# A change to a kernel

A Trainium2 kernel in raw Bass. Each change is traced through the code before it is run; then its result is given, and at the end why.

## The inputs

From the reference program:

~~~python
D_MODEL = 1024
BATCH = 1
SEQ = 256
DEPTH = 1
RET_HEADS = 4
RET_QK_DIM = 128
RET_V_DIM = 256
RET_CHUNK = 128
ROPE_BASE = 10000.0
MOBA_HEADS = 8
MOBA_HEAD_DIM = 128
MOBA_BLOCK = 256
MOBA_TOPK = 3
MOBA_Q_CHUNK = 16
D_FF = 2816
CONV_WIDTH = 3
NORM_EPS = 1e-6
RET_QK = RET_HEADS * RET_QK_DIM
RET_V = RET_HEADS * RET_V_DIM
MOBA_W = MOBA_HEADS * MOBA_HEAD_DIM
IN_SPLITS = (RET_QK, RET_QK, RET_V, RET_V, MOBA_W, MOBA_W, MOBA_W)
D_IN = RET_QK * 2 + RET_V * 2 + MOBA_W * 3
kernel_name = "hybrid_retention_moba_convffn"
_drawn_inputs = setup_inputs
def setup_inputs(seed: int = 0) -> dict:
    key = jax.random.key(seed)
    ks = jax.random.split(key, 18)
    f32 = jnp.float32
    def nrm(k, shape, fan_in):
        return jax.random.normal(k, shape, f32) * (fan_in ** -0.5)
    def gain(k, shape):
        return 1.0 + 0.02 * jax.random.normal(k, shape, f32)
    def small(k, shape):
        return 0.02 * jax.random.normal(k, shape, f32)
    L = DEPTH
    return {
        "x": jax.random.normal(ks[0], (BATCH, SEQ, D_MODEL), f32),
        "attn_norm": gain(ks[1], (L, D_MODEL)),
        "w_in": nrm(ks[2], (L, D_MODEL, D_IN), D_MODEL),
        "ret_norm_gain": gain(ks[3], (L, RET_V)),
        "ret_norm_bias": small(ks[4], (L, RET_V)),
        "moba_q_gain": gain(ks[5], (L, MOBA_HEAD_DIM)),
        "moba_k_gain": gain(ks[6], (L, MOBA_HEAD_DIM)),
        "w_ret_o": nrm(ks[7], (L, RET_V, D_MODEL), RET_V),
        "w_moba_o": nrm(ks[8], (L, MOBA_W, D_MODEL), MOBA_W),
        "w_gate": nrm(ks[9], (L, D_MODEL, 2 * D_MODEL), D_MODEL),
        "b_gate": small(ks[10], (L, 2 * D_MODEL)),
        "w_out": nrm(ks[11], (L, D_MODEL, D_MODEL), D_MODEL),
        "ffn_norm": gain(ks[12], (L, D_MODEL)),
        "w_up": nrm(ks[13], (L, D_MODEL, 2 * D_FF), D_MODEL),
        "conv_w": nrm(ks[14], (L, CONV_WIDTH, 2 * D_FF), CONV_WIDTH),
        "conv_b": small(ks[15], (L, 2 * D_FF)),
        "w_down": nrm(ks[16], (L, D_FF, D_MODEL), D_FF),
    }
def setup_inputs(seed=0):
    import zlib
    import numpy as np
    out = dict(_drawn_inputs(seed))
    spreads = {}
    factors = {'attn_norm': 3.532,
     'ret_norm_gain': 8.0,
     'ret_norm_bias': 8.0,
     'moba_q_gain': 8.0,
     'moba_k_gain': 8.0,
     'b_gate': 8.0,
     'ffn_norm': 12.365,
     'conv_b': 12.013}
    for name, (base, spread) in spreads.items():
        noise = np.random.default_rng([zlib.crc32(name.encode()), seed]).standard_normal(out[name].shape)
        drawn = base * np.exp(spread * noise) if base else spread * noise
        out[name] = __import__('jax').numpy.asarray(drawn.astype(out[name].dtype))
    for name, factor in factors.items():
        out[name] = (out[name] * factor).astype(out[name].dtype)
    return out
~~~

## The kernel

This version passes the check below. Parts that the changes do not touch are left out, as marked.

~~~python
import math
import numpy as np
import concourse.bass as bass
from concourse import mybir
from contextlib import ExitStack
P = 128
SEQ, D = 256, 1024
NT = SEQ // P
KT = D // P
RET_HEADS, RET_QK, RET_V = 4, 128, 256
MOBA_HEADS, HEAD = 8, 128
D_FF = 2816
EPS = 1e-6
BLOCK_COLS = 512
HALF_ELEMS = 2048
SLOTS = 4
# ... lines 17 to 23 left out
MASKED = -3.0e38
(V_R0, V_R1, Q_R, K_R, G_R0, G_R1, Q_M0, Q_M1, K_M0, K_M1, V_M0, V_M1,
 GATE_R0, GATE_R1, RET_O0, RET_O1, GATE_M0, GATE_M1, MOBA_O0, MOBA_O1,
 OUT0, OUT1, UP0) = range(23)
TOKEN_BLOCKS = (V_R0, V_R1, Q_M0, Q_M1, K_M0, K_M1, V_M0, V_M1, OUT0, OUT1, UP0)
DOWN_FIRST_HALF = 2 * (UP0 + UP_BLOCKS)
# ... lines 30 to 37 stand in the diff
def unit(name, j):
    return UNITS[name][0] + j
COL_Q_GAIN, COL_K_GAIN, COL_RET_GAIN, COL_RET_BIAS, COL_GATE_BIAS, COL_CONV = 0, 1, 2, 10, 18, 34
CONV_COLS = 16 * UP_BLOCKS
COLS = COL_CONV + CONV_COLS
# ... lines 43 to 48 stand in the diff
    out_view = out.rearrange("(t p) d -> p t d", p=P)
    with ExitStack() as ctx:
        def sb(name, shape, dt=f32):
            return ctx.enter_context(nc.sbuf_tensor(name, shape, dt))
        def sem(name):
            return ctx.enter_context(nc.semaphore(name))
        raw = [sb(f"w_raw{r}", [P, HALF_ELEMS]) for r in range(SLOTS)]
# ... lines 56 to 77 left out
        area = sb("area", [P, 8192])
# ... lines 79 to 81 left out
        ys = sb("ys", [P, 2048])
        ident = sb("ident", [P, P])
        mask = sb("mask", [P, 2 * P])
        col = sb("col", [P, COLS])
        cos_t = area[:, 0:256]
        sin_t = area[:, 256:512]
        rotary = area[:, 0:512]
        decay = area[:, 512:2048]
        ret_t = area[:, 0:2048].rearrange("p (k s) -> p k s", k=KT)
        gates = area[:, 0:2048].rearrange("p (k s) -> p k s", k=KT)
        qr_t = area[:, 2048:3072].rearrange("p (h s) -> p h s", h=RET_HEADS)
        kr_t = area[:, 3072:4096].rearrange("p (h s) -> p h s", h=RET_HEADS)
        v_r = [part[:, KT:2 * KT, :].rearrange("p (t h) d -> p t h d", t=NT) for part in (a_hi, a_lo)]
        ret_p = [part[:, 0:6, :].rearrange("p k s -> p (k s)").rearrange("p (h s) -> p h s", h=RET_HEADS)
                 for part in (a_hi, a_lo)]
        qm_t = area[:, 2048:4096].rearrange("p (h s) -> p h s", h=MOBA_HEADS)
        km_t = area[:, 4096:6144].rearrange("p (h s) -> p h s", h=MOBA_HEADS)
        g_t = area[:, 6144:8192].rearrange("p (k s) -> p k s", k=KT)
        v_m = area[:, 6144:8192].rearrange("p (t d) -> p t d", t=NT)
        probs_t = area[:, 2048:5120].rearrange("p (h s) -> p h s", h=MOBA_HEADS)
        gain_row = area[:, 5120:6144]
        PAD = 2
        u_in = area[:, 0:2 * 4 * (PAD + SEQ)].rearrange("p (b m s) -> p b m s", b=2, m=4)
        conv = area[:, 2064:2064 + 2048].rearrange("p (b m s) -> p b m s", b=2, m=4)
# ... lines 106 to 109 left out
        prod = area[:, 6144:7168].rearrange("p (b m s) -> p b m s", b=2, m=2)
        x_tok = xs[:, :].rearrange("p (t d) -> p t d", t=NT)
        x_t = xs[:, :].rearrange("p (k s) -> p k s", k=KT)
        hn_t = area[:, 2048:4096].rearrange("p (k s) -> p k s", k=KT)
        y_tok = ys[:, :].rearrange("p (t d) -> p t d", t=NT)
        qn = xs[:, :].rearrange("p (b t d) -> p b t d", b=2, t=NT)
        ret_probs = xs[:, 0:1536].rearrange("p (h s) -> p h s", h=4)
# ... lines 117 to 122 stand in the diff
        x_chan_loaded = [sem(f"x_chan_loaded{c}") for c in range(len(X_PIECES))]
        xg_hi_ready = sem("xg_hi_ready")
        xg_lo_ready = sem("xg_lo_ready")
        hn_ready = sem("hn_ready")
        warm_done = sem("warm_done")
        hi_ready = sem("hi_ready")
        lo_ready = sem("lo_ready")
# ... lines 130 to 133 left out
        unit_made = sem("unit_made")
        unit_read = [sem(f"unit_read{k}") for k in range(4)]
        x_loaded = [sem(f"x_loaded{t}") for t in range(NT)]
        ident_loaded = sem("ident_loaded")
        rotary_loaded = sem("rotary_loaded")
        tables_loaded = sem("tables_loaded")
# ... lines 140 to 142 left out
        sums_x = [sem(f"sums_x{t}") for t in range(NT)]
# ... lines 144 to 174 left out
        conv_gate_done = sem("conv_gate_done")
        silu_done = sem("silu_done")
        prod_ready = sem("prod_ready")
        a_hi_ready = sem("a_hi_ready")
        a_split = sem("a_split")
        piece_summed = sem("piece_summed")
# ... lines 181 to 186 stand in the diff
            return bank[4 + u % 4]
        def wait_unit_read(eng, u):
            eng.wait_ge(unit_read[u % 4], u // 4 + 1)
        def wait_bank_read(eng, b, j):
            eng.wait_ge(bank_read[b % 2], 2 * (b // 2) + j + 1)
        def block_bank(b, j):
            return bank[2 * (b % 2) + j]
        def w_parts(n, r=None):
            r = n % SLOTS if r is None else r
# ... lines 196 to 203 left out
        def _(sp):
            def load_quarters(r, q0, q1, done):
                part = weights[r, 32 * q0:32 * q1, :].rearrange("g (s c) -> (g s) c", c=512 * (q1 - q0))
                sp.dma_start(raw[r][:, 512 * q0:512 * q1], part).then_inc(done, 16)
            def load_x_chan(c, piece):
                k0, k1 = X_PIECES[c]
                a, z = 2 * KT + SEQ * k0 if k0 else 0, 2 * KT + SEQ * k1
                sp.dma_start(x_head[:, a:z], piece).then_inc(x_chan_loaded[c], 16)
# ... lines 212 to 217 left out
            load_quarters(0, 3, 4, raw_loaded[0])
            load_x_chan(3, x_chan3)
            for r in range(1, SLOTS):
                load_quarters(r, 0, 2, raw_start[r + 2])
                load_quarters(r, 2, 4, raw_loaded[r])
                if r == 2:
                    for t in range(NT):
                        sp.dma_start(y_tok[:, t, :], x_view[:, t, :]).then_inc(x_loaded[t], 16)
            sp.dma_start(ident[:, :], ident_in).then_inc(ident_loaded, 16)
            for r in range(SLOTS):
                sp.wait_ge(lo_ready, r + 1)
                sp.dma_start(raw[r][:, :], weights[SLOTS + r]).then_inc(raw_loaded[r], 16)
                if r == 0:
                    sp.dma_start(rotary, rotary_in).then_inc(rotary_loaded, 16)
                if r == SLOTS - 1:
# ... lines 233 to 240 stand in the diff
            for n in range(SLOTS * (ROUNDS + 1), HALVES):
                sp.wait_ge(lo_ready, n - SLOTS + 1)
                sp.dma_start(raw[n % SLOTS][:, :], weights[n]).then_inc(raw_loaded[n % SLOTS], 16)
            for q, (t, c0, c1) in enumerate(OUT_PIECES):
                sp.wait_ge(out_ready, q + 1)
                sp.dma_start(out_view[:, t, c0:c1], y_tok[:, t, c0:c1]).then_inc(stored, 16)
            sp.wait_ge(stored, 16 * len(OUT_PIECES))
        @block.gpsimd
        def _(pool):
            done = [0]
            def step(ins):
                done[0] += 1
                ins.then_inc(pool_step, 1)
                pool.wait_ge(pool_step, done[0])
# ... lines 255 to 260 stand in the diff
                pool.wait_ge(sums_x[t], 1)
                inv_sqrt(inv_x[:, t:t + 1], ss_x[:, t:t + 1], 1.0 / D, 1).then_inc(inv_x_ready, 1)
            pool.wait_ge(gn_stats_ready, 1)
            inv_sqrt(gn_rstd[:, :], gn_mv[:, :, 1], 1.0, 8).then_inc(gn_rstd_ready, 1)
# ... lines 265 to 270 stand in the diff
            for t in range(NT):
                pool.wait_ge(sums_x2, 2 * t + 1)
                step(nc.gpsimd.tensor_scalar(inv_x2[:, t:t + 1], ss_x2[:, 2 * t:2 * t + 1], 1.0 / D, EPS,
                                             ALU.mult, ALU.add))
                pool.wait_ge(sums_x2, 2 * t + 2)
                step(nc.gpsimd.tensor_scalar(inv_x2[:, t:t + 1], ss_x2[:, 2 * t + 1:2 * t + 2], 1.0 / D,
                                             inv_x2[:, t:t + 1], ALU.mult, ALU.add))
# ... lines 278 to 280 left out
        def _(pe):
# ... lines 282 to 285 left out
            def start_unit(name, j):
                u = unit(name, j)
                if u >= 4:
                    wait_unit_read(pe, u - 4)
                return ubank(u)
            def token_half(out_banks, n, tiles, first, last):
                hi, lo = (w.rearrange("p (k c) -> p k c", k=4) for w in w_parts(n))
                for kk, t in [(kk, t) for kk in range(4) for t in range(NT)]:
                    k = tiles[kk]
                    s_hi, s_lo = (part[:, k, P * t:P * t + P] for part in (h_hi, h_lo))
# ... lines 296 to 300 left out
            def first_half(b, h):
                n = 2 * b + h
                out_banks = [block_bank(b, t)[:, :] for t in range(NT)]
                hi, lo = (w.rearrange("p (k c) -> p k c", k=4) for w in w_parts(n))
                for kk in range(4):
# ... lines 306 to 309 left out
                    for t in range(NT):
# ... lines 311 to 313 left out
                    for t in range(NT):
# ... lines 315 to 317 left out
                    else:
                        pe.wait_ge(lo_ready, n + 1)
                    for t in range(NT):
# ... lines 321 to 323 left out
            def token_block(b):
                for h in range(2):
                    n = 2 * b + h
                    pe.wait_ge(lo_ready, n + 1)
                    if h == 0:
                        wait_bank_free(b)
                    token_half([block_bank(b, t) for t in range(NT)], n, range(4 * h, 4 * h + 4), h == 0, h == 1)\
# ... lines 331 to 342 left out
            def channel_block(b, r_hi, r_lo, between=None):
                for h in range(2):
                    n = 2 * b + h
                    pe.wait_ge(lo_ready, n + 1)
# ... lines 347 to 350 left out
                    channel_half([block_bank(b, 0), block_bank(b, 1)], n, n % SLOTS, r_hi, r_lo, h)\
                        .then_inc(half_used, 1)
                    if h == 0 and between:
                        between()
            def transposes(name, j, pieces):
                o = start_unit(name, j)
# ... lines 357 to 366 stand in the diff
            def keep_warm(count):
                for _ in range(count):
                    ins = mm(bank[7][:, :].rearrange("p (b c) -> p b c", b=4), zeros, zeros_4, start=True, stop=True)
                return ins
            keep_warm(WARM_UP).then_inc(warm_done, 1)
            def inv_rows():
                pe.wait_ge(ident_loaded, 16)
                pe.wait_ge(inv_x_ready, NT)
                o = start_unit("inv_row", 0)
                for t in range(NT):
                    ins = mm(o[:, P * t:P * t + P], inv_x[:, t:t + 1].broadcast_to([P, P]), ident[:, :],
                             start=(t == 0), stop=(t == NT - 1))
                ins.then_inc(unit_made, 1)
            def tail_ret_scores():
                for h in range(RET_HEADS):
                    if h == 0:
                        pe.wait_ge(rot_ready, 4)
                    o = start_unit("ret_scores", h)
                    mm(o[:, 0:SEQ], kr_t[:, h, 0:P], qr_t[:, h, :], start=True, stop=False)
                    mm(o[:, SEQ:SEQ + P], kr_t[:, h, P:SEQ], qr_t[:, h, P:SEQ], start=False, stop=True)\
                        .then_inc(unit_made, 1)
# ... lines 388 to 392 left out
            def tail_ret_out():
                wait_bank_read(pe, V_R0, 1)
                wait_bank_read(pe, V_R1, 1)
                for h in range(RET_HEADS):
                    pe.wait_ge(ret_p_split, h + 1)
                    o = start_unit("ret_out", h)
                    v0, v1 = ([part[:, t, h, :] for part in v_r] for t in range(NT))
                    p0, p1, p2 = ([part[:, h, P * c:P * c + P] for part in ret_p] for c in range(3))
                    split_product(o[:, 0:RET_V], p0, v0, True, False)
                    split_product(o[:, RET_V:2 * RET_V], p1, v0, False, False)
                    split_product(o[:, RET_V:2 * RET_V], p2, v1, False, True).then_inc(unit_made, 1)
            def tail_ret_transpose(g):
                for j in range(2):
                    i = 2 * g + j
                    wait_unit_read(pe, unit("ret_out", i))
                    transposes(f"ret_t{g}", j,
                               [y_tok[:, t, P * k:P * k + P] for k in (2 * i, 2 * i + 1) for t in range(NT)])
            def tail_scores(g):
# ... lines 411 to 418 stand in the diff
                        .then_inc(unit_made, 1)
            def tail_probs(g):
                for j in range(4):
                    pe.wait_ge(probs_ready, 4 * g + j + 1)
                    transposes(f"probs{g}", j, [probs[g][:, j, P * c:P * c + P] for c in range(3)])
            def tail_moba_out(g):
                if g == 0:
                    wait_bank_read(pe, V_M0, 1)
                    wait_bank_read(pe, V_M1, 1)
                for j in range(2):
                    o = start_unit(f"moba_out{g}", j)
                    for i in range(2):
                        h = 4 * g + 2 * j + i
                        wait_unit_read(pe, unit(f"probs{g}", 2 * j + i))
                        v0, v1 = (v_m[:, t, HEAD * h:HEAD * h + HEAD] for t in range(NT))
# ... lines 434 to 436 left out
                    ins.then_inc(unit_made, 1)
# ... lines 438 to 442 left out
            channel_block(Q_R, xg_hi, xg_lo)
            channel_block(K_R, xg_hi, xg_lo)
            channel_block(G_R0, h_hi, h_lo)
            tail_ret_scores()
            channel_block(G_R1, h_hi, h_lo)
# ... lines 448 to 462 stand in the diff
            tail_scores(1)
            channel_block(GATE_R1, h_hi, h_lo)
            tail_probs(0)
            pe.wait_ge(ret_split, 4)
            channel_block(RET_O0, a_hi, a_lo, lambda: tail_moba_out(0))
# ... lines 468 to 471 left out
            wait_unit_read(pe, unit("moba_out1", 1))
            channel_block(MOBA_O0, a_hi[:, KT:2 * KT], a_lo[:, KT:2 * KT])
            channel_block(MOBA_O1, a_hi[:, KT:2 * KT], a_lo[:, KT:2 * KT])
            def one_tile(o, n, t, kh, first, last, after=None):
                hi, lo = (w.rearrange("p (k c) -> p k c", k=4) for w in w_parts(n))
                for kk in range(4):
                    k = 4 * kh + kk
                    s_hi, s_lo = (part[:, k, P * t:P * t + P] for part in (h_hi, h_lo))
# ... lines 480 to 492 left out
            for t in range(NT):
                for q in range(4):
                    n, kh, c = 2 * OUT0 + q, q // 2, q % 2
                    if t == 0:
                        pe.wait_ge(lo_ready, n + 1)
# ... lines 498 to 503 left out
                    elif t == 1:
# ... lines 505 to 507 left out
            for t in range(NT):
                wait_bank_read(pe, OUT0, t)
                o = block_bank(UP0, t)
                for h in range(2):
                    n = 2 * UP0 + h
                    pe.wait_ge(lo_ready, n + 1)
                    wait_unit_read(pe, unit(f"h2_t{t}", h))
# ... lines 515 to 518 left out
                    elif t == 1:
                        ins.then_inc(half_used, 1)
            def up_half(b, n, free, slot, jj, h):
                pe.wait_ge(lo_ready, n + 1)
# ... lines 523 to 530 left out
            with pe.Fori(1, UP_BLOCKS // 2) as i:
# ... lines 532 to 536 left out
            for j in range(DOWN_HALVES):
                n = DOWN_FIRST_HALF + j
                pe.wait_ge(lo_ready, n + 1)
# ... lines 540 to 557 left out
                for kk, t in [(kk, t) for kk in range(2) for t in range(NT)]:
# ... lines 559 to 568 left out
        def _(act):
            A = nc.scalar.activation
            nc.scalar.preload_act_table(ACT.Square)
            def split(n, r=None, count=None):
                r = n % SLOTS if r is None else r
                act.wait_ge(raw_loaded[r], 16 * (n // SLOTS + 1) if count is None else count)
                if not isinstance(n, int) or n >= SLOTS:
                    act.wait_ge(half_used, n - (SLOTS - 1))
                A(w_parts(n, r)[0], raw[r][:, :], ACT.Copy).then_inc(hi_ready, 1)
            def split_quarter(n, q):
                if q == (2 if n else 3):
                    act.wait_ge(raw_loaded[n], 16)
                elif q == 0 or n == 0:
                    act.wait_ge(raw_start[n + 2 if n else q], 16)
                c = slice(512 * q, 512 * q + 512)
                A(w_parts(n)[0][:, c], raw[n][:, c], ACT.Copy).then_inc(piece_hi, 1)
            def xg_high(k):
                A(xg_hi[:, k, :], x_t[:, k, :], ACT.Identity, scale=gain_col[:, k:k + 1]).then_inc(xg_hi_ready, 1)
# ... lines 587 to 593 left out
            for t, scratch in enumerate((square_out, square_out2)):
                act.wait_ge(x_loaded[t], 16)
                A(scratch, y_tok[:, t, :], ACT.Square, accum_out=ss_x[:, t:t + 1]).then_inc(sums_x[t], 1)
            for q in range(4):
                split_quarter(3, q)
            def copy_block(b, dst):
                for t in range(NT):
                    act.wait_ge(half_used, 2 * b + 2)
                    A(dst(t), block_bank(b, t)[:, :], ACT.Copy).then_inc(bank_read[b % 2], 1)
            def ret_values_high(b):
                for t in range(NT):
# ... lines 605 to 607 left out
                    A(v_r[0][:, t, h:h + 2, :], block_bank(b, t)[:, :].rearrange("p (h d) -> p h d", h=2), ACT.Identity,
                      scale=inv_x[:, t:t + 1]).then_inc(v_hi_ready, 1)
            def ret_probs_high():
                for h in range(RET_HEADS):
                    wait_unit_read(act, unit("ret_scores", h))
                    A(ret_p[0][:, h, :], ret_probs[:, h, :], ACT.Copy).then_inc(ret_p_hi_ready, 1)
            def h_high():
                for kh in range(2):
                    k = slice(4 * kh, 4 * kh + 4)
                    if kh == 0:
                        act.wait_ge(hn_ready, 1)
# ... lines 619 to 631 stand in the diff
                    k = 4 * (b - G_R0) + 2 * j
                    A(g_t[:, k:k + 2, :], block_bank(b, j)[:, :].rearrange("p (m s) -> p m s", m=2), ACT.Silu)\
                        .then_inc(bank_read[b % 2], 1)
            def square_heads(b):
                act.wait_ge(half_used, 2 * b + 2)
                if b > Q_M0:
                    act.wait_ge(sums_qk, 2 * (b - Q_M0))
                for t in range(NT):
                    for h in range(4):
                        ins = A(discard[:, 4 * t + h, :], block_bank(b, t)[:, HEAD * h:HEAD * h + HEAD], ACT.Square,
                                accum_out=ss_qk[:, b - Q_M0, 4 * t + h:4 * t + h + 1])
                    ins.then_inc(sums_qk, 1)
            def sigmoid_gates(b, first, bias):
                act.wait_ge(half_used, 2 * b + 2)
                for j in range(2):
                    if first == GATE_M0:
                        wait_bank_read(act, RET_O1, 1)
                    for i in range(2):
                        k = 4 * (b - first) + 2 * j + i
                        c = COL_GATE_BIAS + bias + k
                        ins = A(gates[:, k, :], block_bank(b, j)[:, SEQ * i:SEQ * i + SEQ], ACT.Sigmoid,
                                bias=col[:, c:c + 1])
                    ins.then_inc(bank_read[b % 2], 1)
            def ret_read(g):
                for j in range(2):
                    u = unit(f"ret_t{g}", j)
                    act.wait_ge(unit_made, u + 1)
                    for i in range(2):
                        k = 4 * g + 2 * j + i
                        ins = A(ret_t[:, k, :], ubank(u)[:, SEQ * i:SEQ * i + SEQ], ACT.Identity,
                                scale=col[:, COL_RET_GAIN + k:COL_RET_GAIN + k + 1],
                                bias=col[:, COL_RET_BIAS + k:COL_RET_BIAS + k + 1])
                    ins.then_inc(unit_read[u % 4], 1)
                for j in range(2 * g, 2 * g + 2):
                    act.wait_ge(ret_gated, j + 1)
                    A(a_hi[:, 2 * j:2 * j + 2, :], ret_t[:, 2 * j:2 * j + 2, :], ACT.Copy).then_inc(ret_hi_ready, 1)
            def exps(g):
                act.wait_ge(neg_max_ready, g + 1)
                for j in range(4):
                    for c, (lo_c, hi_c) in enumerate(((0, P), (P, P + SEQ))):
                        i = 8 * g + 2 * j + c
                        ins = A(probs[g][:, j, lo_c:hi_c], probs[g][:, j, lo_c:hi_c], ACT.Exp, scale=QK_SCALE,
                                bias=neg_max[:, i:i + 1], accum_out=row_sum[:, i:i + 1])
                ins.then_inc(exp_done, 1)
            def probs_read(g):
                for j in range(4):
                    u = unit(f"probs{g}", j)
                    act.wait_ge(unit_made, u + 1)
                    A(probs_t[:, 4 * g + j, :], ubank(u)[:, 0:3 * P], ACT.Copy).then_inc(unit_read[u % 4], 1)
            def attn_read(g):
                for j in range(2):
                    u = unit(f"moba_out{g}", j)
                    k = KT + 4 * g + 2 * j
                    act.wait_ge(unit_made, u + 1)
                    A(a_hi[:, k:k + 2, :], ubank(u)[:, :].rearrange("p (m s) -> p m s", m=2), ACT.Copy)\
                        .then_inc(attn_hi_ready, 1)
            def merged_high(b):
                for j in range(2):
                    i = 2 * (b - MOBA_O0) + j
                    act.wait_ge(merged_ready, i + 1)
                    A(h_hi[:, 2 * i:2 * i + 2, :], merged[:, 2 * i:2 * i + 2, :], ACT.Copy).then_inc(merged_hi_ready, 1)
            def square_x2(t, c):
                wait_bank_read(act, OUT0 + c, t)
                A(y_tok[:, t, 512 * c:512 * c + 512], x_tok[:, t, 512 * c:512 * c + 512], ACT.Square,
                  accum_out=ss_x2[:, 2 * t + c:2 * t + c + 1]).then_inc(sums_x2, 1)
            def h2_high(t):
                for kh in range(2):
                    u = unit(f"h2_t{t}", kh)
                    act.wait_ge(unit_made, u + 1)
                    A(h_hi[:, 4 * kh:4 * kh + 4, P * t:P * t + P],
                      ubank(u)[:, :].rearrange("p (k s) -> p k s", k=4), ACT.Copy).then_inc(h2_hi_ready, 1)
            def up_tok_read(t):
                if t == 0:
                    act.wait_ge(up_summed, 1)
                else:
                    act.wait_ge(half_used, 2 * UP0 + 2)
                A(y_tok[:, t, 0:512], block_bank(UP0, t)[:, :], ACT.Copy).then_inc(up_tok_ready, 1)
            first = {
# ... lines 710 to 721 stand in the diff
                GATE_M0: lambda: sigmoid_gates(GATE_M0, GATE_M0, KT),
                GATE_M1: lambda: sigmoid_gates(GATE_M1, GATE_M0, KT),
                MOBA_O0: lambda: merged_high(MOBA_O0), MOBA_O1: lambda: merged_high(MOBA_O1),
            }
            second = {
                V_R0: lambda: ret_values_high(V_R0), V_R1: h_high, G_R0: ret_probs_high,
                Q_M1: lambda: ret_read(0), K_M0: lambda: ret_read(1),
                V_M1: lambda: exps(0),
# ... lines 730 to 752 left out
            def up_read(jj, used, conv_before, read, conv_col):
# ... lines 754 to 756 left out
                for j in range(2):
                    A(u_in[:, jj, 2 * j:2 * j + 2, PAD:PAD + SEQ],
                      bank[2 * jj + j][:, :].rearrange("p (m s) -> p m s", m=2), ACT.Copy)
                    for i in range(2):
                        m = 2 * j + i
                        ins = A(conv[:, jj, m, :], bank[2 * jj + j][:, SEQ * i:SEQ * i + SEQ], ACT.Identity,
                                scale=conv_col(4 * m + 2), bias=conv_col(4 * m + 3))
                    ins.then_inc(bank_read[jj], 1)
                up_silu(jj, read)
            def up_silu(jj, read):
                act.wait_ge(conv_gate_done, read)
                A(conv[:, jj, 0:2, :], conv[:, jj, 0:2, :], ACT.Silu).then_inc(silu_done, 1)
            def up_high(jj, k, ready):
                act.wait_ge(prod_ready, ready)
                A(a_hi[:, k, :], prod[:, jj, :, :], ACT.Copy).then_inc(a_hi_ready, 1)
            def up_chan_read():
                for t in range(NT):
# ... lines 774 to 776 left out
                    u = unit("up_chan", t)
                    act.wait_ge(unit_made, u + 1)
                    A(u_in[:, 0, :, PAD + P * t:PAD + P * t + P], ubank(u)[:, :].rearrange("p (m s) -> p m s", m=4),
                      ACT.Copy).then_inc(up_in_ready, 1)
                act.wait_ge(up_in_ready, NT)
                for j in range(2):
                    for m in (2 * j, 2 * j + 1):
                        c = COL_CONV + 4 * m
                        ins = A(conv[:, 0, m, :], u_in[:, 0, m, PAD:PAD + SEQ], ACT.Identity,
                                scale=col[:, c + 2:c + 3], bias=col[:, c + 3:c + 4])
# ... lines 787 to 791 left out
            up_read(1, 2 * UP0 + 4, None, 2, lambda c: col[:, COL_CONV + 16 + c:COL_CONV + 16 + c + 1])
# ... lines 793 to 795 left out
            with act.Fori(1, UP_BLOCKS // 2) as i:
                for jj in range(2):
                    up_read(jj, i * 4 + (2 * UP0 + 2 * jj + 2), i * 2 + (jj - 1),
                            i * 2 + (jj + 1), lambda c: col[:, bass.ds(i * 32 + (COL_CONV + 16 * jj + c), 1)])
                    r = 2 * jj
                    split(i * 4 + (2 * UP0 + 4 + r), r, i * 16 + 16 * ((2 * UP0 + 4) // SLOTS + 1))
                    up_high(jj, bass.ds(i * 4 + 2 * jj, 2), i * 2 + (jj + 1))
                    r = 2 * jj + 1
                    split(i * 4 + (2 * UP0 + 4 + r), r, i * 16 + 16 * ((2 * UP0 + 4) // SLOTS + 1))
            b = UP_BLOCKS - 1
            up_read(0, DOWN_FIRST_HALF, b - 1, b + 1,
                    lambda c: col[:, COL_CONV + 16 * b + c:COL_CONV + 16 * b + c + 1])
# ... lines 808 to 811 left out
        def _(dve):
# ... lines 813 to 820 left out
            def split(n, r=None):
                r = n % SLOTS if r is None else r
                dve.wait_ge(hi_ready, n - 3)
                hi, lo = w_parts(n, r)
                tt(lo, raw[r][:, :], hi.bitcast(f32), ALU.subtract).then_inc(lo_ready, 1)
            def split_quarter(n, q):
# ... lines 827 to 829 left out
                tt(lo[:, c], raw[n][:, c], hi[:, c].bitcast(f32), ALU.subtract)\
                    .then_inc(piece_lo if q < 3 else lo_ready, 1)
            def xg_low(k):
                dve.wait_ge(xg_hi_ready, k + 1)
                stt(out=xg_lo[:, k, :], in0=x_t[:, k, :], scalar=gain_col[:, k:k + 1], in1=xg_hi[:, k, :].bitcast(f32),
                    op0=ALU.mult, op1=ALU.subtract).then_inc(xg_lo_ready, 1)
            def scale_tables():
                u = unit("inv_row", 0)
                dve.wait_ge(unit_made, u + 1)
                dve.wait_ge(rotary_loaded, 16)
                for table in (cos_t, sin_t):
                    ins = tt(table, table, ubank(u)[:, 0:SEQ], ALU.mult)
                step(ins)
            def normalise():
                u = unit("inv_row", 0)
                for k in range(KT):
                    ins = stt(out=hn_t[:, k, :], in0=x_t[:, k, :], scalar=gain_col[:, k:k + 1], in1=ubank(u)[:, 0:SEQ],
                              op0=ALU.mult, op1=ALU.mult)
                    if k == 3:
                        ins.then_inc(hn_ready, 1)
                ins.then_inc(unit_read[u % 4], 1)
# ... lines 851 to 866 left out
            def rotate(b):
                dve.wait_ge(half_used, 2 * b + 2)
                half = RET_QK // 2
                tmp = ys[:, 0:512].rearrange("p (h s) -> p h s", h=2)
                def spread(table, a, z):
                    return table[a:z, :].unsqueeze(1).broadcast_to([z - a, 2, SEQ])
                for j in range(2):
                    ps = block_bank(b, j)[:, :].rearrange("p (h s) -> p h s", h=2)
                    dst = (qr_t if b == Q_R else kr_t)[:, 2 * j:2 * j + 2, :]
                    tt(dst, ps, spread(cos_t, 0, P), ALU.mult)
                    tt(tmp[0:half], ps[half:P], spread(sin_t, half, P), ALU.mult)
                    tt(tmp[half:P], ps[0:half], spread(sin_t, 0, half), ALU.mult).then_inc(bank_read[b % 2], 1)
                    wait_bank_read(dve, b, j)
                    tt(dst, dst, tmp, ALU.add).then_inc(rot_ready, 1)
                    dve.wait_ge(rot_ready, 2 * (b - Q_R) + j + 1)
            def decays():
                dve.wait_ge(tables_loaded, 48)
                for h in range(RET_HEADS):
                    u = unit("ret_scores", h)
                    dve.wait_ge(unit_made, u + 1)
                    tt(ret_probs[:, h, :], ubank(u)[:, 0:3 * P], decay[:, 3 * P * h:3 * P * h + 3 * P], ALU.mult)\
                        .then_inc(unit_read[u % 4], 1)
# ... lines 889 to 893 left out
            def ret_values_low(b):
                for t in range(NT):
                    dve.wait_ge(v_hi_ready, 2 * (b - V_R0) + t + 1)
                    h = 2 * (b - V_R0)
                    stt(out=v_r[1][:, t, h:h + 2, :], in0=block_bank(b, t)[:, :].rearrange("p (h d) -> p h d", h=2),
                        scalar=inv_x[:, t:t + 1], in1=v_r[0][:, t, h:h + 2, :].bitcast(f32),
                        op0=ALU.mult, op1=ALU.subtract).then_inc(bank_read[b % 2], 1)
            def group_stats():
                for h in range(RET_HEADS):
                    dve.wait_ge(unit_made, unit("ret_out", h) + 1)
                    for t in range(NT):
                        ins = nc.vector.bn_stats(gn_stats[:, 2 * h + t, :],
                                                 ubank(unit("ret_out", h))[:, RET_V * t:RET_V * t + RET_V])
# ... lines 907 to 911 left out
            def group_norm():
                dve.wait_ge(gn_rstd_ready, 1)
                for h in range(RET_HEADS):
                    u = unit("ret_out", h)
                    for t in range(NT):
                        i = 2 * h + t
                        ins = ts(y_tok[:, t, RET_V * h:RET_V * h + RET_V], ubank(u)[:, RET_V * t:RET_V * t + RET_V],
                                 gn_mv[:, i, 0:1], gn_rstd[:, i:i + 1], ALU.subtract, ALU.mult)
                    ins.then_inc(unit_read[u % 4], 1)
            def qk_norm(b):
# ... lines 922 to 933 stand in the diff
                    k = slice(2 * j, 2 * j + 2)
                    tt(ret_t[:, k, :], ret_t[:, k, :], g_t[:, k, :], ALU.mult).then_inc(ret_gated, 1)
            def ret_low(g):
                for j in range(2 * g, 2 * g + 2):
                    k = slice(2 * j, 2 * j + 2)
                    dve.wait_ge(ret_hi_ready, j + 1)
                    tt(a_lo[:, k, :], ret_t[:, k, :], a_hi[:, k, :].bitcast(f32), ALU.subtract).then_inc(ret_split, 1)
            def masked_max(g):
                for j in range(4):
                    u = unit(f"scores{g}", j)
                    dve.wait_ge(unit_made, u + 1)
                    for c, (lo_c, hi_c) in enumerate(((0, P), (P, P + SEQ))):
                        i = 8 * g + 2 * j + c
                        ins = nc.vector.tensor_tensor_reduce(
                            out=probs[g][:, j, lo_c:hi_c], in0=ubank(u)[:, lo_c:hi_c],
                            in1=mask[:, 2 * P - (hi_c - lo_c):2 * P], scale=1.0, scalar=MASKED,
                            op0=ALU.add, op1=ALU.max, accum_out=row_max[:, i:i + 1])
                    ins.then_inc(unit_read[u % 4], 1)
                wait_unit_read(dve, unit(f"scores{g}", 3))
                ts(neg_max[:, 8 * g:8 * g + 8], row_max[:, 8 * g:8 * g + 8], -QK_SCALE, None, ALU.mult)\
                    .then_inc(neg_max_ready, 1)
            def normalise_probs(g):
                dve.wait_ge(exp_done, g + 1)
                step(nc.vector.reciprocal(inv_sum[:, 8 * g:8 * g + 8], row_sum[:, 8 * g:8 * g + 8]))
                for j in range(4):
                    for c, (lo_c, hi_c) in enumerate(((0, P), (P, P + SEQ))):
                        i = 8 * g + 2 * j + c
                        ins = ts(probs[g][:, j, lo_c:hi_c], probs[g][:, j, lo_c:hi_c], inv_sum[:, i:i + 1], None,
                                 ALU.mult)
                    ins.then_inc(probs_ready, 1)
            def attn_low(g):
                for j in range(2):
                    u = unit(f"moba_out{g}", j)
                    k = slice(KT + 4 * g + 2 * j, KT + 4 * g + 2 * j + 2)
                    dve.wait_ge(attn_hi_ready, 2 * g + j + 1)
                    tt(a_lo[:, k, :], ubank(u)[:, :].rearrange("p (m s) -> p m s", m=2), a_hi[:, k, :].bitcast(f32),
                       ALU.subtract).then_inc(unit_read[u % 4], 1)
            def gate_ret(b):
                dve.wait_ge(half_used, 2 * b + 2)
                if b == RET_O0:
                    dve.wait_ge(unit_made, unit("probs1", 3) + 1)
                    wait_bank_read(dve, GATE_R0, 1)
                    wait_bank_read(dve, GATE_R1, 1)
                for j in range(2):
                    k = slice(4 * (b - RET_O0) + 2 * j, 4 * (b - RET_O0) + 2 * j + 2)
                    tt(merged[:, k, :], block_bank(b, j)[:, :].rearrange("p (m s) -> p m s", m=2), gates[:, k, :],
                       ALU.mult).then_inc(bank_read[b % 2], 1)
                wait_bank_read(dve, b, 1)
            def gate_moba(b):
# ... lines 983 to 986 left out
                for j in range(2):
                    i = 2 * (b - MOBA_O0) + j
                    k = slice(2 * i, 2 * i + 2)
                    tt(gates[:, k, :], block_bank(b, j)[:, :].rearrange("p (m s) -> p m s", m=2), gates[:, k, :],
                       ALU.mult).then_inc(bank_read[b % 2], 1)
# ... lines 992 to 1008 left out
            def normalise2(t):
# ... lines 1010 to 1012 left out
                for c in range(2):
                    stt(out=y_tok[:, t, 512 * c:512 * c + 512], in0=x_tok[:, t, 512 * c:512 * c + 512],
                        scalar=inv_x2[:, t:t + 1], in1=gain_row[:, 512 * c:512 * c + 512],
                        op0=ALU.mult, op1=ALU.mult).then_inc(xn2_ready, 1)
            def h2_low(t):
                for kh in range(2):
                    u = unit(f"h2_t{t}", kh)
                    dve.wait_ge(h2_hi_ready, 2 * t + kh + 1)
                    part = (slice(None), slice(4 * kh, 4 * kh + 4), slice(P * t, P * t + P))
                    tt(h_lo[part], ubank(u)[:, :].rearrange("p (k s) -> p k s", k=4), h_hi[part].bitcast(f32),
                       ALU.subtract).then_inc(unit_read[u % 4], 1)
            first = {
# ... lines 1025 to 1027 left out
                V_M1: lambda: masked_max(0), GATE_R0: lambda: masked_max(1),
# ... lines 1029 to 1031 left out
            second = {
# ... lines 1033 to 1035 left out
                Q_M0: lambda: qk_norm(Q_M0), Q_M1: lambda: (qk_norm(Q_M1), ret_gate(0), ret_low(0)),
                K_M0: lambda: (qk_norm(K_M0), ret_gate(1), ret_low(1)),
                K_M1: lambda: qk_norm(K_M1),
                V_M1: lambda: normalise_probs(0), GATE_R0: lambda: normalise_probs(1),
                RET_O0: lambda: gate_ret(RET_O0),
            }
            for b in range(OUT0):
                if b == MOBA_O1:
                    split(2 * b + 4)
                first.get(b, lambda: None)()
                if b != MOBA_O1:
# ... lines 1047 to 1052 stand in the diff
            split(2 * UP0)
            split(2 * UP0 + 1)
            residual(1, 0)
            h2_low(0)
            residual(1, 1)
            normalise2(1)
# ... lines 1059 to 1064 left out
            def up_conv(jj, read, silu, conv_col, conv_steps):
                for j in range(2):
                    dve.wait_ge(bank_read[jj], read(j))
                    for tap in (1, 0):
                        for i in range(2):
                            m = 2 * j + i
                            ins = stt(out=conv[:, jj, m, :], in0=u_in[:, jj, m, tap:tap + SEQ],
                                      scalar=conv_col(4 * m + tap), in1=conv[:, jj, m, :], op0=ALU.mult, op1=ALU.add)
# ... lines 1073 to 1078 left out
                tt(prod[:, jj, :, :], conv[:, jj, 0:2, :], conv[:, jj, 2:4, :], ALU.mult).then_inc(prod_ready, 1)
# ... lines 1080 to 1086 left out
            for b in range(2):
                up_conv(b, lambda j: UP0 + j + 1, b + 1,
                        lambda c: col[:, COL_CONV + 16 * b + c:COL_CONV + 16 * b + c + 1],
# ... lines 1090 to 1094 left out
            with dve.Fori(1, UP_BLOCKS // 2) as i:
                for jj in range(2):
                    up_conv(jj, lambda j: i * 2 + (UP0 + j + 1), i * 2 + (jj + 1),
                            lambda c: col[:, bass.ds(i * 32 + (COL_CONV + 16 * jj + c), 1)],
# ... lines 1099 to 1105 left out
            up_conv(0, lambda j: UP0 + b + j + 1, b + 1,
                    lambda c: col[:, COL_CONV + 16 * b + c:COL_CONV + 16 * b + c + 1],
# ... lines 1108 to 1123 left out
def _pack_weights(w_in, w_gate, w_ret_o, w_moba_o, w_out, w_up, w_down):
# ... lines 1125 to 1137 left out
    for n in range(SLOTS):
# ... lines 1139 to 1156 left out
    return rotary, decay, mask, np.eye(P, dtype=np.float32)
def kernel(x, attn_norm, w_in, ret_norm_gain, ret_norm_bias, moba_q_gain, moba_k_gain, w_ret_o, w_moba_o,
# ... lines 1159 to 1166 left out
    arrays = {
# ... lines 1168 to 1170 left out
        "weights": _pack_weights(*(a[n][0] for n in ("w_in", "w_gate", "w_ret_o", "w_moba_o", "w_out", "w_up",
# ... lines 1172 to 1186 left out
~~~

## The check

Each version is built for the chip and then run in the instruction-level simulator with its race detector on. The run must end, and the outputs must be finite and agree with the reference within bounds. A version can fail by a data race, a semaphore race, a deadlock, NaN or inf, wrong values, a read of memory that it has not written, or a refusal by the build. The simulator fills memory that was never written with NaN and refuses most reads of bytes that still belong to an earlier tile.

## Change 1, to the kernel above

~~~diff
--- before.py
+++ after.py
@@ -30,8 +30,8 @@
 OUT_PIECES = ((0, 0, 512), (0, 512, 1024), (1, 0, 512), (1, 512, 768), (1, 768, 1024))
 HALVES = DOWN_FIRST_HALF + DOWN_HALVES
 UNITS = {}
-for _name, _count in (("inv_row", 1), ("ret_scores", 4), ("ret_out", 4), ("q_m0", 2), ("ret_t0", 2),
-                      ("q_m1", 2), ("ret_t1", 2), ("k_m0", 2), ("k_m1", 2), ("scores0", 4), ("scores1", 4),
+for _name, _count in (("inv_row", 1), ("ret_scores", 4), ("ret_out", 4), ("ret_t0", 2),
+                      ("ret_t1", 2), ("scores0", 4), ("scores1", 4),
                       ("probs0", 4), ("moba_out0", 2), ("probs1", 4), ("moba_out1", 2), ("h2_t0", 2), ("h2_t1", 2),
                       ("up_chan", 2)):
     UNITS[_name] = (sum(c for _, c in UNITS.values()), _count)
@@ -43,6 +43,7 @@
 def hybrid_layer(nc, x, x_chan0, x_chan1, x_chan2, x_chan3, weights, gain_row_in, cols, ident_in, mask_in, rotary_in, decay_in, out):
     f32 = mybir.dt.float32
     f32r = mybir.dt.float32r
+    u16 = mybir.dt.uint16
     ALU = mybir.AluOpType
     ACT = mybir.ActivationFunctionType
     x_view = x.rearrange("(t p) d -> p t d", p=P)
@@ -117,6 +118,9 @@
         probs = [xs[:, 0:1536].rearrange("p (h s) -> p h s", h=4),
                  ys[:, 0:1536].rearrange("p (h s) -> p h s", h=4)]
         merged = ys[:, :].rearrange("p (k s) -> p k s", k=KT)
+        planes, turned = ([part.bitcast(u16).rearrange(form, t=NT, w=2, h=4) for part in parts] for form, parts in (
+            ("p (t w h c) -> p t w h c", (area[:, 4096:5120], ys[:, 0:1024])),
+            ("p (t w h s) -> p t w h s", (area[:, 5120:6144], ys[:, 1024:2048]))))
         bank = [ctx.enter_context(nc.psum_tensor(f"bank{i}", [P, 512], f32)) for i in range(8)]
         raw_loaded = [sem(f"raw_loaded{r}") for r in range(SLOTS)]
         raw_start = [sem(f"raw_start{i}") for i in range(SLOTS - 1 + 3)]
@@ -181,6 +185,11 @@
         last_columns_added = sem("last_columns_added")
         out_ready = sem("out_ready")
         stored = sem("stored")
+        planes_ready = sem("planes_ready")
+        heads_turned = [[sem(f"heads_turned{i}{t}") for t in range(NT)] for i in range(2)]
+        heads_joined = sem("heads_joined")
+        gains_ready = sem("gains_ready")
+        k_scaled = sem("k_scaled")
         dve_step = sem("dve_step")
         pool_step = sem("pool_step")
         def ubank(u):
@@ -233,8 +242,23 @@
                     sp.dma_start(decay, decay_in).then_inc(tables_loaded, 16)
                     sp.dma_start(mask[:, :], mask_in).then_inc(tables_loaded, 16)
                     sp.dma_start(col[:, :], cols).then_inc(tables_loaded, 16)
+            def turn_heads(q):
+                for t in range(NT):
+                    sp.wait_ge(planes_ready, 2 * q + t + 1)
+                    if q % 2:
+                        sp.wait_ge(heads_joined, 2 * (q - 1) + t + 1)
+                    for w in range(2):
+                        for h in range(4):
+                            sp.dma_start(turned[q // 2][:, t, w, h, :], planes[q // 2][:, t, w, h, :], transpose=True)\
+                                .then_inc(heads_turned[q % 2][t], 16)
             ROUNDS = (HALVES - SLOTS) // SLOTS
-            with sp.Fori(1, ROUNDS) as i:
+            TURN_LAST = 2 * K_M1 + 9
+            for n in range(2 * SLOTS, TURN_LAST + 1):
+                sp.wait_ge(lo_ready, n - SLOTS + 1)
+                sp.dma_start(raw[n % SLOTS][:, :], weights[n]).then_inc(raw_loaded[n % SLOTS], 16)
+                if n >= 2 * Q_M0 + 9 and n % 2:
+                    turn_heads((n - 9) // 2 - Q_M0)
+            with sp.Fori(TURN_LAST // SLOTS, ROUNDS) as i:
                 for r in range(SLOTS):
                     sp.wait_ge(lo_ready, i * SLOTS + (r + 1))
                     sp.dma_start(raw[r][:, :], weights[i * SLOTS + (r + SLOTS)]).then_inc(raw_loaded[r], 16)
@@ -255,6 +279,16 @@
             def inv_sqrt(dst, src, factor, width):
                 step(nc.gpsimd.tensor_scalar(dst, src, factor, EPS, ALU.mult, ALU.add))
                 return nc.gpsimd.tensor_tensor(dst, dst, neg_half[:, 0:width], ALU.pow)
+            def split_words(q):
+                for t in range(NT):
+                    wait_bank_read(pool, Q_M0 + q, t)
+                    if q % 2:
+                        pool.wait_ge(heads_turned[0][t], 16 * 8 * (q // 2 + 1))
+                    elif q:
+                        pool.wait_ge(unit_made, unit("ret_t1", 1) + 1)
+                    nc.gpsimd.tensor_copy(planes[q // 2][:, t].rearrange("p w h c -> p w (h c)"),
+                                          qn[:, q % 2, t].bitcast(u16).rearrange("p (c w) -> p w c", w=2))\
+                        .then_inc(planes_ready, 1)
             nc.gpsimd.memset(w_parts(SLOTS - 1)[1][:, 0:P].bitcast(f32), 0.0).then_inc(zeros_ready, 1)
             step(nc.gpsimd.memset(neg_half[:, :], -0.5))
             for t in range(NT):
@@ -265,6 +299,9 @@
             for q in range(4):
                 pool.wait_ge(sums_qk, 2 * (q + 1))
                 inv_sqrt(inv_qk[:, q, :], ss_qk[:, q, :], 1.0 / HEAD, 8).then_inc(inv_qk_ready, 1)
+                split_words(q)
+            nc.gpsimd.tensor_tensor(col[:, COL_K_GAIN:COL_K_GAIN + 1], col[:, COL_K_GAIN:COL_K_GAIN + 1],
+                                    col[:, COL_Q_GAIN:COL_Q_GAIN + 1], ALU.mult).then_inc(gains_ready, 1)
             pool.wait_ge(unit_made, unit("probs0", 3) + 1)
             pool.dma_start(x_tok, x_view).then_inc(x_again, 16)
             pool.dma_start(gain_row, gain_row_in.partition_broadcast(P)).then_inc(gain2_loaded, 16)
@@ -357,10 +394,6 @@
                 for c, piece in enumerate(pieces):
                     ins = nc.tensor.transpose(o[:, P * c:P * c + P], piece, ident[:, :])
                 ins.then_inc(unit_made, 1)
-            def head_transposes(name, b, src):
-                for t in range(NT):
-                    wait_bank_read(pe, b, t)
-                    transposes(name, t, [src[:, t, P * h:P * h + P] for h in range(4)])
             pe.wait_ge(zeros_ready, 1)
             zeros = w_parts(SLOTS - 1)[1][:, 0:P]
             zeros_4 = zeros.unsqueeze(1).broadcast_to([P, 4, P])
@@ -411,8 +444,8 @@
                 for j in range(4):
                     h = 4 * g + j
                     if j == 0:
-                        for which in ("q_m", "k_m"):
-                            wait_unit_read(pe, unit(f"{which}{g}", 1))
+                        pe.wait_ge(heads_joined, 2 * g + 2)
+                        pe.wait_ge(k_scaled, NT * (g + 1))
                     o = start_unit(f"scores{g}", j)
                     mm(o[:, 0:P], qm_t[:, h, 0:P], km_t[:, h, 0:P], start=True, stop=False)
                     mm(o[:, P:P + SEQ], qm_t[:, h, P:SEQ], km_t[:, h, :], start=False, stop=True)\
@@ -448,15 +481,11 @@
             tail_ret_out()
             token_block(Q_M0)
             token_block(Q_M1)
-            head_transposes("q_m0", Q_M0, qn[:, 0])
             tail_ret_transpose(0)
             token_block(K_M0)
-            head_transposes("q_m1", Q_M1, qn[:, 1])
             tail_ret_transpose(1)
             token_block(K_M1)
-            head_transposes("k_m0", K_M0, qn[:, 0])
             token_block(V_M0)
-            head_transposes("k_m1", K_M1, qn[:, 1])
             token_block(V_M1)
             tail_scores(0)
             channel_block(GATE_R0, h_hi, h_lo)
@@ -619,13 +648,12 @@
                     else:
                         wait_unit_read(act, unit("inv_row", 0))
                     A(h_hi[:, k, :], hn_t[:, k, :], ACT.Copy).then_inc(h_hi_ready, 1)
-            def head_read(name, dst, gain):
-                act.wait_ge(tables_loaded, 48)
+            def scale_keys(g):
+                act.wait_ge(gains_ready, 1)
                 for t in range(NT):
-                    u = unit(name, t)
-                    act.wait_ge(unit_made, u + 1)
-                    A(dst[:, :, P * t:P * t + P], ubank(u)[:, :].rearrange("p (h s) -> p h s", h=4),
-                      ACT.Identity, scale=col[:, gain:gain + 1]).then_inc(unit_read[u % 4], 1)
+                    act.wait_ge(heads_joined, 2 * (2 + g) + t + 1)
+                    part = km_t[:, 4 * g:4 * g + 4, P * t:P * t + P]
+                    A(part, part, ACT.Identity, scale=col[:, COL_K_GAIN:COL_K_GAIN + 1]).then_inc(k_scaled, 1)
             def silu_gates(b):
                 act.wait_ge(half_used, 2 * b + 2)
                 for j in range(2):
@@ -710,12 +738,10 @@
                 V_R1: lambda: ret_values_high(V_R1),
                 G_R0: lambda: silu_gates(G_R0), G_R1: lambda: silu_gates(G_R1),
                 Q_M0: lambda: square_heads(Q_M0),
-                Q_M1: lambda: (head_read("q_m0", qm_t[:, 0:4], COL_Q_GAIN), square_heads(Q_M1)),
-                K_M0: lambda: (head_read("q_m1", qm_t[:, 4:8], COL_Q_GAIN), square_heads(K_M0)),
-                K_M1: lambda: (head_read("k_m0", km_t[:, 0:4], COL_K_GAIN), square_heads(K_M1)),
-                V_M0: lambda: (head_read("k_m1", km_t[:, 4:8], COL_K_GAIN),
-                               copy_block(V_M0, lambda t: v_m[:, t, 0:512])),
-                V_M1: lambda: copy_block(V_M1, lambda t: v_m[:, t, 512:1024]),
+                Q_M1: lambda: square_heads(Q_M1), K_M0: lambda: square_heads(K_M0),
+                K_M1: lambda: square_heads(K_M1),
+                V_M0: lambda: (copy_block(V_M0, lambda t: v_m[:, t, 0:512]), scale_keys(0)),
+                V_M1: lambda: (copy_block(V_M1, lambda t: v_m[:, t, 512:1024]), scale_keys(1)),
                 GATE_R0: lambda: exps(1),
                 GATE_R1: lambda: sigmoid_gates(GATE_R1, GATE_R0, 0),
                 RET_O0: lambda: (attn_read(0), probs_read(1)), RET_O1: lambda: attn_read(1),
@@ -922,12 +948,18 @@
                 q = b - Q_M0
                 dve.wait_ge(inv_qk_ready, q + 1)
                 if q >= 2:
-                    dve.wait_ge(unit_made, unit(f"q_m{q - 2}", 1) + 1)
+                    dve.wait_ge(planes_ready, 2 * (q - 2) + 2)
                 for t in range(NT):
                     tt(qn[:, q % 2, t].rearrange("p (h d) -> p h d", h=4),
                        block_bank(b, t)[:, :].rearrange("p (h d) -> p h d", h=4),
                        inv_qk[:, q, 4 * t:4 * t + 4].unsqueeze(2).broadcast_to([P, 4, HEAD]), ALU.mult)\
                         .then_inc(bank_read[b % 2], 1)
+            def join_words(q):
+                for t in range(NT):
+                    dve.wait_ge(heads_turned[q % 2][t], 16 * 8 * (q // 2 + 1))
+                    dst = (qm_t if q < 2 else km_t)[:, 4 * (q % 2):4 * (q % 2) + 4, P * t:P * t + P]
+                    nc.vector.tensor_copy(dst.bitcast(u16).rearrange("p h (s w) -> p w h s", w=2), turned[q // 2][:, t])\
+                        .then_inc(heads_joined, 1)
             def ret_gate(g):
                 for j in range(2 * g, 2 * g + 2):
                     wait_unit_read(dve, unit(f"ret_t{g}", j % 2))
@@ -1047,6 +1079,8 @@
                     split(2 * b + 4)
                 second.get(b, lambda: None)()
                 split(2 * b + 5)
+                if Q_M1 <= b <= V_M0:
+                    join_words(b - Q_M1)
             residual(0, 0)
             residual(0, 1)
             normalise2(0)
~~~

### Trace

1. Hunks in order.
- `UNITS`: drops q_m0, q_m1, k_m0, k_m1 (8 units). Units turn in PSUM banks 4 to 7.
- `u16`: a dtype name.
- `planes`, `turned`: u16 views. Pair 0 is area[4096:5120] and area[5120:6144]; pair 1 is ys[0:1024] and ys[1024:2048].
- Semaphores: planes_ready, heads_turned[2][2], heads_joined, gains_ready, k_scaled.
- SP: weight loads n=8..27 unrolled, `turn_heads` transposing DMAs, Fori start moved.
- Pool: `split_words`, and a product of the two gain columns.
- PE: `head_transposes` and its calls removed, new waits in `tail_scores`.
- ACT: `head_read` becomes `scale_keys`, which scales km_t in place.
- DVE: new wait in `qk_norm`, new `join_words`, called for b=7..10.

2. Units. inv_row 0, ret_scores 1-4, ret_out 5-8, ret_t0 9-10, ret_t1 11-12, scores0 13-16, scores1 17-20, probs0 21-24. scores0 was 21 and is 13, so later units keep their banks. PE creates 9,10 after block Q_M1 and 11,12 after K_M0, in numeric order. Units 9 to 12 wait for reads of 5 to 8, which `group_norm` gives. Units 13 to 16 wait for 9 to 12, which `ret_read` gives. No removed unit name is still used in the printed lines. The numbering closes.

3. SP loads. Q_M0=6 and K_M1=9, so TURN_LAST=27 and the Fori starts at 27//4=6, whose first load is 6*4+0+4=28 with wait 25=28-3. Static load n waits n-3, the same rule. No half is skipped or loaded twice. Turns follow odd n: 21, 23, 25, 27 give q=0, 1, 2, 3.

4. Does SP stall in a cycle? DVE block b issues split(2b+4), second, split(2b+5), join.
- n=21 needs lo_ready 18, which split(17) at b=6 gives after qk_norm(6). turn(0) needs planes_ready 1,2, which pool makes after bank_read[0] reaches 7,8.
- join(0), b=7, needs heads_turned[0][t] ≥ 128, given by turn(0).
- n=23 needs lo_ready 20, given by split(19), before join(0). turn(1) needs planes_ready 3,4 (pool waits for turn(0)) and heads_joined 1,2 from join(0).
- join(1), b=8, needs turn(1). Halves 22,23 for b=9 are loaded at or before n=23.
- n=25 needs lo_ready 22, given by split(21) at b=8. turn(2) needs planes_ready 5,6, and pool waits unit_made ≥ 13, which PE gives after K_M0.
- join(2), b=9, needs heads_turned[0] ≥ 256. Halves 24,25 do not lie behind it.
- n=27 needs lo_ready 24, given by split(23) at b=9. turn(3) needs heads_joined 5,6 and planes_ready 7,8. join(3), b=10, follows.
Pool computes inv_qk for q=3 only after split_words(2), which needs unit 12. Unit 12 needs `group_norm`, whose place in `first`/`second` is left out, but `ret_gate(0)` in DVE's Q_M1 entry already needs ret_t0, and pool's wait needs only PE to reach the end of K_M0. No cycle appears.

5. ACT and PE waits. scale_keys(0) sits at b=10 behind half_used 22 and needs heads_joined 5,6 from the end of DVE b=9. It also needs gains_ready, issued on pool after split_words(3), which depends on turn(2) and qk_norm(9). scale_keys(1) at b=11 needs 7,8 from join(3), behind split(25), and half 25 needs half_used 22 only. PE waits k_scaled 2 after block V_M1, which needs lo_ready 24. DVE reaches masked_max(0) only at b=11. ACT's exact place for its splits is left out; by its half_used waits they belong to the same blocks. Closed for the printed lines.

6. planes[0] reuse. q=1 overwrites what q=0's DMAs read; pool waits `heads_turned[0][t]` at 16*8*1 = 128, all eight DMAs of that t. The Trainium skill's DMA page says partial counts prove nothing when DMAs share a semaphore; here each wait is for the full total. q=3 over planes[1] waits 256, the sum of q=0 and q=2. Could q=2's increments satisfy a 128 wait early? turn(2) is issued after turn(1) saw heads_joined 2, after all q=0 increments. Likewise turn(3) waits for join(2), which follows join(1)'s wait. No semaphore race.

7. turned reuse. q=1 and q=3 wait `heads_joined, 2 * (q - 1) + t + 1`: 1,2 and 5,6, after the read of that t slot. Closed.

8. km_t is area[4096:6144], exactly planes[0] and turned[0]. join(2) writes area[4096:5120], last read by turn(1); join(1) waited 128 on heads_turned[1] for both t earlier on DVE. join(3) writes area[5120:6144], last read by join(1); join(3) waits 256 on heads_turned[1], and turn(3) waited for heads_joined 5,6, which follow join(1). join(0), join(1) write area[2048:4096], over qr_t and kr_t; ret_scores were finished before ret_out. Closed.

9. ys. planes[1] and turned[1] overwrite y_tok, which ret_t0/ret_t1 transposes read. Pool's `unit_made, unit("ret_t1", 1) + 1` is 13, and SP writes turned[1] after planes_ready 5. probs[1] in ys is written after scores1, which needs k_scaled 4, hence heads_joined 8. Closed.

10. qn. qk_norm q=2 waits planes_ready 2, q=3 waits 4, after the pool reads of the same half. masked_max(0) writes xs[0:1536], covering qn[:,1,0], which split_words(3) reads. Scores0 needs only join(2); but DVE passed join(3) at b=10, and that needed planes_ready 7,8. The wait in join(3) orders it.

11. Who filled col for pool and ACT? Pool has no tables_loaded wait and ACT lost its own. DVE's `decays` waits `tables_loaded, 48`, then releases ret_scores units; group_norm and qk_norm come later, so pool is behind it through ret_t1's unit_made and ACT's `ret_read` through unit_made of ret_t0. Column 1 is read only by `scale_keys`, behind gains_ready. Closed.

12. v_m. copy_block(V_M0) overwrites g_t without the old k_m1 wait. ACT's `ret_read(1)` at K_M0 already waited ret_gated 4. Closed.

13. Legality and values. Each transpose is 128x128, 2-byte, SBUF destination, offsets multiples of 256 bytes, from SP: inside the Trainium skill's DMA transpose table, though it names bf16 and fp16, not uint16. All transposes are on one stream. Split maps [P,1024] u16 to (w,c) = [2,512] on both sides; GpSimd touches SBUF only. Values up to 65535 are exact in fp32. Join maps turned[c,w,h,s] to word 2s+w of dst[c,h]: [P,2,4,128] on both sides, w unchanged. Keys times kg*qg equals q*qg times k*kg in the dot product. Closed.

14. pool's wait on bank_read[0] ≥ 10 (q=2): the next increments are ACT's for V_M0, after PE sees that bank free; that wait_bank_free body is left out. The tenth is still DVE's.

15. Open: `discard`, written by `square_heads` during blocks 6 to 9, is defined in left-out lines. If it lay in area[5120:6144], it would now meet turned[0]. Other scratch views of area[4096:6144] are also unseen. Nothing printed puts them there.

16. Weighing. No printed line yields a cycle, an unordered access or a wrong index. The riskiest new access is km_t laid over planes[0]/turned[0], closed by join(1)'s heads_turned wait for planes[0] and by join(3)'s for turned[0]; the xs overwrite by masked_max(0) is closed by join(3)'s wait. What remains is acceptance of the u16 transposing DMA and the unseen scratch. The forecast is a pass.

Verdict before the run: it passes the check (chance of passing: 77 in 100).

### Result

The version passed the check. It also gave the right result on a Trainium2 chip.

## Why change 1 passed

A near version failed with a semaphore race:

~~~text
SemaphoreRace: SP (I-156) increments semaphore 181:heads_turned0 from 256 to 272 and is not ordered after DVE (I-3928)'s wait for it >= 256, which can be met by SP (I-133) (incremented it to 144), SP (I-134) (incremented it to 160), SP (I-135) (incremented it to 176), SP (I-136) (incremented it to 192), SP (I-137) (incremented it to 208), SP (I-138) (incremented it to 224), SP (I-139) (incremented it to 240), SP (I-140) (incremented it to 256) and also by SP (I-134) (incremented it to 160), SP (I-135) (incremented it to 176), SP (I-136) (incremented it to 192), SP (I-137) (incremented it to 208), SP (I-138) (incremented it to 224), SP (I-139) (incremented it to 240), SP (I-140) (incremented  [cut]
~~~

From that version to this one:

~~~diff
--- before.py
+++ after.py
@@ -187,5 +187,5 @@
         stored = sem("stored")
         planes_ready = sem("planes_ready")
-        heads_turned = [sem(f"heads_turned{t}") for t in range(NT)]
+        heads_turned = [[sem(f"heads_turned{i}{t}") for t in range(NT)] for i in range(2)]
         heads_joined = sem("heads_joined")
         gains_ready = sem("gains_ready")
@@ -251,5 +251,5 @@
                         for h in range(4):
                             sp.dma_start(turned[q // 2][:, t, w, h, :], planes[q // 2][:, t, w, h, :], transpose=True)\
-                                .then_inc(heads_turned[t], 16)
+                                .then_inc(heads_turned[q % 2][t], 16)
             ROUNDS = (HALVES - SLOTS) // SLOTS
             TURN_LAST = 2 * K_M1 + 9
@@ -284,5 +284,5 @@
                     wait_bank_read(pool, Q_M0 + q, t)
                     if q % 2:
-                        pool.wait_ge(heads_turned[t], 16 * 8 * q)
+                        pool.wait_ge(heads_turned[0][t], 16 * 8 * (q // 2 + 1))
                     elif q:
                         pool.wait_ge(unit_made, unit("ret_t1", 1) + 1)
@@ -957,5 +957,5 @@
             def join_words(q):
                 for t in range(NT):
-                    dve.wait_ge(heads_turned[t], 16 * 8 * (q + 1))
+                    dve.wait_ge(heads_turned[q % 2][t], 16 * 8 * (q // 2 + 1))
                     dst = (qm_t if q < 2 else km_t)[:, 4 * (q % 2):4 * (q % 2) + 4, P * t:P * t + P]
                     nc.vector.tensor_copy(dst.bitcast(u16).rearrange("p h (s w) -> p w h s", w=2), turned[q // 2][:, t])\
~~~

The change could most easily have broken in the counts of the transposing DMAs. The near version used one semaphore per `t` for all four turns. The message has SP I-133 to I-140 raise `heads_turned0` to 256, eight DMAs of 16, by the counts `turn_heads(1)`. DVE I-3928 waits for 256, which in `16 * 8 * (q + 1)` is `join_words(1)`. SP I-156 then raises it to 272, the first increment of `turn_heads(2)`.

Even turns skip `if q % 2:`, so `turn_heads(2)` waits only for `planes_ready` 5 and 6. Pool reaches those after `qk_norm(K_M0)`, which DVE issues before `join_words(1)`. The load of half 25 ahead of the turn waits for `lo_ready` 22, from `split(21)`, also before `join_words(1)`. So nothing orders that increment after the wait, or after the increments of `turn_heads(1)` that the wait counts.

`.then_inc(heads_turned[q % 2][t], 16)` puts turns 1 and 2 on different semaphores. On set 0, turn 2 follows turn 1 on SP. Turn 1 waited for `heads_joined` 1, 2 and `planes_ready` 3, 4, so the 128 waits of both DVE and Pool have passed. On set 1, turn 3 waits for `heads_joined` 5, 6, which follow `join_words(1)` on DVE.

The deciding rule is in the message: a later increment must be ordered after a wait it could meet, or after the increments that the wait counts. The Trainium skill's DMA page gives the physical side: DMAs in flight on one semaphore can fill its count before the earlier data lands. The near version on a chip: not run.

The trace in hindsight. The forecast was right. Step 6 decided it: full 128 and 256 totals, with turn 2 after every wait for 128 on set 0 and turn 3 after `join_words(1)`.

- Step 4, "needs only PE to reach the end of K_M0": `tail_ret_transpose(1)` also waits for the reads of `ret_out` units 7 and 8.
- Step 5, "half 25 needs half_used 22 only": its ACT split also waits for `raw_loaded[1]` at 112.
- Step 10, "Scores0 needs only join(2)": it also needs `k_scaled` 2, and `scale_keys(0)` waits for `gains_ready`, which Pool gives after `split_words(3)`.
- Step 11, "Column 1 is read only by `scale_keys`": Pool's product reads it too.

Steps 4, 5, 14 and 15 leaned on left-out lines. The result settles the uint16 transposing DMA and, for this run, the unseen scratch and the missing cycle.

To carry over. When rounds of DMAs reuse one completion semaphore across engines, check for each wait that the next round's first increment is ordered after that wait has passed, or after the increments that the wait counts. Ordering only the buffers is not enough; alternating semaphores works when the rounds of each set are ordered so.
